# A change to a kernel

A Trainium2 kernel in raw Bass. Each change is traced through the code before it is run; then its result is given, and at the end why.

## The inputs

From the reference program:

~~~python
D_MODEL = 1024
BATCH = 1
SEQ = 256
DEPTH = 1
CHUNK = 64
Q_BLOCK = 128
SB_HEADS = 8
SB_HEAD_DIM = 64
DA_HEADS = 4
DA_HEAD_DIM = 64
SB_WIDTH = SB_HEADS * SB_HEAD_DIM
DA_WIDTH = DA_HEADS * 2 * DA_HEAD_DIM
IN_WIDTH = 3 * SB_WIDTH + 3 * DA_WIDTH
N_BRANCH = 2
ROPE_THETA = 500000.0
ROPE_DIM = DA_HEAD_DIM // 4
D_FF = ((8 * D_MODEL // 3 + 255) // 256) * 256
EPS = 1e-6
NEG_INF = -1e30
DEPTH_2 = 2
N_A = DEPTH_2 // 2
N_B = DEPTH_2 - N_A
RMS_EPS = 1e-6
FOX_HEADS = 16
FOX_HEAD_DIM = D_MODEL // FOX_HEADS
FOX_WIDTH = FOX_HEADS * FOX_HEAD_DIM
MLA_HEADS = 16
MLA_NOPE = 64
MLA_ROPE = 32
MLA_V = 64
KV_RANK = 4 * MLA_V
Q_RANK = 12 * MLA_V
ROPE_THETA_2 = 10000.0
D_FF_2 = ((8 * D_MODEL // 3 + 255) // 256) * 256
_drawn_inputs = setup_inputs
def setup_inputs(seed=0):
    out = dict(first_inputs(seed))
    for name, value in second_inputs(seed + 1).items():
        if name != "x":
            out[name + "_2"] = value
    return out
def setup_inputs(seed=0):
    import zlib
    import numpy as np
    out = dict(_drawn_inputs(seed))
    spreads = {}
    factors = {'g_q': 4.433,
     'g_k': 5.702,
     'lam_q1': 8.0,
     'lam_k2': 2.751,
     'g_sub': 4.644,
     'b_gate': 8.0,
     'g_ffn': 3.568,
     'attn_norm_2': 6.24,
     'ffn_norm_2': 3.477,
     'kv_norm_2': 8.0,
     'ckv_norm_2': 8.0,
     'cq_norm_2': 8.0,
     'final_norm_2': 2.785}
    for name, (base, spread) in spreads.items():
        noise = np.random.default_rng([zlib.crc32(name.encode()), seed]).standard_normal(out[name].shape)
        drawn = base * np.exp(spread * noise) if base else spread * noise
        out[name] = __import__('jax').numpy.asarray(drawn.astype(out[name].dtype))
    for name, factor in factors.items():
        out[name] = (out[name] * factor).astype(out[name].dtype)
    return out
~~~

## The kernel

This version passes the check below. Parts that the changes do not touch are left out, as marked.

~~~python
from contextlib import ExitStack
import numpy as np
import concourse.bass as bass
from concourse import mybir
P = 128
TOK = 256
D = 1024
NC = D // P
DFF = ((8 * D // 3 + 255) // 256) * 256
NG = DFF // 256
SLAB = 1024
SLOTS = 6
# ... lines 13 to 18 stand in the diff
NORMS = 7
LAMBDA_INIT = 0.2
TWO_PI = (6.28125, 0.0019350051879882812, 3.0199157663e-07)
SB, DA, GATE, BRANCH, WOUT, FFN1 = 0, 12, 24, 40, 48, 56
FOX = FFN1 + 6 * NG
FOXO = FOX + 24
FFN2 = FOXO + 8
DQ = FFN2 + 6 * NG
KVA = DQ + 6
G0 = KVA + 3
UK = G0 + 3
UV = UK + 2
GAP = UV + 2
UQ = GAP + 1
MLAO = UQ + 9
FFN3 = MLAO + 8
NSLAB = FFN3 + 6 * NG
V_GAIN = 0
V_BGATE = 64
V_CKV = 80
V_CQ = 82
V_GQ = 88
V_GK = 89
V_GSUB = 90
V_LAM = 91
V_BF = V_LAM + 256
V_WF = V_BF + 16
V_END = V_WF + 128
C_ID = 0
C_ONES = 128
C_PAIR = 256
C_ROT = 384
C_TRI = 512
C_NEG = 640
C_TRIF = 768
C_MCHUNK = 1024
C_MCAUSAL = 1408
C_COS = 1792
C_SIN = 2048
C_COLS = 2304
C_END = 2307
SB_AT = {DA + 3 * c: c for c in range(4)}
DA_AT = {GATE + 1 + 3 * h: h for h in range(4)}
FOX_AT = {FOX + s: k for k, s in enumerate((6, 8, 10, 12, 15, 17, 21, 23))}
MLA_STEPS = "V0 V1 R1 A1 B1 R2 A2 B2 R3 A3 B3".split()
MLA_ROWS = len(MLA_STEPS)
MLA_AT = {2 * k: k for k in range(8)}
MLA_LAST = 14
def trunk(nc, xT_d, slab_d, vec_d, con_d, pos_d, out_d):
    f32, f32r, i32 = mybir.dt.float32, mybir.dt.float32r, mybir.dt.int32
    ALU, ACT = mybir.AluOpType, mybir.ActivationFunctionType
    with ExitStack() as ctx:
        def sb(name, shape, dt=f32):
            return ctx.enter_context(nc.sbuf_tensor(name, shape, dt))
        def sem(name):
            return ctx.enter_context(nc.semaphore(name))
# ... lines 75 to 79 left out
        a_hi, a_lo = a_pair[:, :, 0:TOK], a_pair[:, :, TOK:2 * TOK]
# ... lines 81 to 88 left out
        sq = sb("sq", [P, 2 * TOK])
# ... lines 90 to 92 left out
        sumsq = sb("sumsq", [P, TOK])
# ... lines 94 to 100 left out
        bank = [ctx.enter_context(nc.psum_tensor(f"bank{i}", [P, 512], f32)) for i in range(8)]
        def span(t, a, n):
            return t[:, a:a + n]
# ... lines 104 to 106 left out
        sb_v = span(arena, 2048, 1024).rearrange("p (t n) -> p t n", t=2)
        da_q, da_k = chunks(arena, 3072, 4), chunks(arena, 4096, 4)
        da_v = span(arena, 5120, 1024).rearrange("p (t n) -> p t n", t=2)
        gates = chunks(arena, 6144, 16)
        fox_q, fox_k = chunks(arena, 0, 8), chunks(arena, 2048, 8)
        fox_v = span(arena, 4096, 2048).rearrange("p (t n) -> p t n", t=2)
        mla_q, mla_k = chunks(arena, 0, 16), chunks(arena, 4096, 16)
        mla_v = span(arena, 8192, 2048).rearrange("p (t n) -> p t n", t=2)
        eps_v = span(arena, 8192, TOK)
        k_rope = span(arena, 3840, TOK)
# ... lines 117 to 121 left out
        sp_hi, sp_lo = (span(arena_r, at, 1024).rearrange("p (e n) -> p e n", e=2) for at in (4096, 5120))
        osq_hi, osq_lo = span(arena_r, 4096, TOK), span(arena_r, 5120, TOK)
        tri = span(arena_r, 6144, 2 * P)
        pick = sb("pick", [P, HEADS], f32r)
        decay = span(arena_r, 6144, 384)
# ... lines 127 to 130 left out
        wf = span(vec, V_WF, 128).rearrange("p (k h) -> p k h", h=HEADS)
        wf_split = sb("wf_split", [P, NC, 32], f32r)
        wf_hi, wf_lo = wf_split[:, :, 0:16], wf_split[:, :, 16:32]
        ident = span(con, C_ID, P)
        ones = span(con, C_ONES, P)
        eps = span(con, C_COLS, 1)
# ... lines 137 to 149 left out
        sum_done, r_ready, col_ready = sem("sum_done"), sem("r_ready"), sem("col_ready")
# ... lines 151 to 184 left out
        sq_made, sq_added, sq_first = sem("sq_made"), sem("sq_added"), sem("sq_first")
# ... lines 186 to 191 left out
        def latent(i):
            if i < 6:
                return span(vec, V_CQ + i, 1), cq_hi[:, i, :], cq_lo[:, i, :]
            return span(vec, V_CKV + i - 6, 1), ckv_hi[:, i - 6, :], ckv_lo[:, i - 6, :]
        def lat_bank(i):
            return half((4, 0, 1, 2)[i % 4], 0)
        def gain(m, c):
            return span(vec, V_GAIN + 8 * m + c, 1)
        def half(b, i):
            return bank[b][:, i * TOK:(i + 1) * TOK]
# ... lines 202 to 208 left out
        def soft_bank(g):
            if g < HEADS:
                return bank[4 if g % 2 else 6]
            k = (g - HEADS) // 2
            if g % 2:
                return bank[3 if 2 * k < MLA_ROWS else 4]
            return bank[6]
# ... lines 216 to 220 left out
        def da_pair(side, j):
            return span(arena, (3072, 4096)[side] + 2 * TOK * j, 2 * TOK)
        PAIR_SUMS = ((1, 0), (0, 0), (1, 1), (0, 1))
        def pair_bank(side, j):
            return bank[(1, 0)[side] if j else 3]
# ... lines 226 to 248 left out
        def add_index(m):
            return 7 * m + (6 if m > 4 else 0)
# ... lines 251 to 330 left out
            ffn_loads(FFN3, 1)
            for i, (c, count) in enumerate(OUT_PARTS[:-1]):
                sp.wait_ge(out_ready, i + 1)
                sp.dma_start(out_d[:, c:c + count, :], outT[:, c:c + count, :]).then_inc(out_done, 16)
            sp.wait_ge(out_done, 16 * len(OUT_PARTS))
        @block.tensor
        def _(pe):
            def mm(out, lhsT, rhs, start):
                return nc.tensor.matmul(out, lhsT, rhs, start=start, stop=True, skip_group_check=True)
            def by_weights(slot, col, out, x_hi, x_lo, start):
                hi, lo = w_hi[:, slot, col:col + P], w_lo[:, slot, col:col + P]
                mm(out, hi, x_hi, start)
                mm(out, hi, x_lo, False)
                return mm(out, lo, x_hi, False)
            def by_tokens(hi, lo, out, x_hi, x_lo, start):
                mm(out, x_hi, hi, start)
                mm(out, x_lo, hi, False)
                return mm(out, x_hi, lo, False)
            def first_column_slabs(n, outs, m):
                pe.wait_ge(lo_made, n + len(outs))
                def product(i, k, low):
                    slot, w = (n + i) % SLOTS, slice(k * P, k * P + P)
                    if low:
                        return mm(outs[i], w_hi[:, slot, w], a_lo[:, k, :], False)
                    mm(outs[i], w_hi[:, slot, w], a_hi[:, k, :], k == 0)
                    mm(outs[i], w_lo[:, slot, w], a_hi[:, k, :], False)
                for k in range(NC + 1):
                    if k < NC:
                        pe.wait_ge(ahi_ready, 8 * m + k + 1)
                        product(0, k, False)
                    if k:
                        if len(outs) == 2:
                            product(1, k - 1, False)
                        pe.wait_ge(alo_ready, 8 * m + k)
                        last = [product(i, k - 1, True) for i in range(len(outs))]
                for ins in last:
                    ins.then_inc(slab_done, 1)
            def very_first_slabs():
                for i, ks in ((0, range(0, 4)), (0, range(4, 6)), (1, range(0, 4)), (0, range(6, 8)), (1, range(4, 8))):
                    for k in ks:
                        if k == 0:
                            pe.wait_ge(half_lo[i], 1)
                        if k == 4:
                            pe.wait_ge(lo_made, i + 1)
                        pe.wait_ge(alo_ready, k + 1)
# ... lines 376 to 384 stand in the diff
                last.then_inc(slab_done, 1)
            def row_slab(n, slot, x_hi, x_lo, first, free={}, order=range(NC), between=None):
                pe.wait_ge(lo_made, n + 1)
                for c in order:
                    if c in free:
                        pe.wait_ge(*free[c])
                    if between and c == 2:
                        between()
                    last = by_weights(slot, c * P, acc(c), x_hi, x_lo, first and c % 2 == 0)
                last.then_inc(slab_done, 1)
            def last_rows(n, xs, hi_ready, lo_ready, head=4):
                def ended(c, last):
                    if c in (1, 3, 5):
                        last.then_inc(acc_done, 1)
                s0, s1 = n % SLOTS, (n + 1) % SLOTS
                x_hi, x_lo = xs[1]
                pe.wait_ge(*lo_ready[0])
                pe.wait_ge(lo_made, n + 1)
                for c in range(head):
                    by_weights(s0, c * P, acc(c), *xs[0], False)
                pe.wait_ge(*hi_ready[1])
                pe.wait_ge(lo_made, n + 2)
                for c in range(head):
                    mm(acc(c), w_hi[:, s1, c * P:c * P + P], x_hi, False)
                    mm(acc(c), w_lo[:, s1, c * P:c * P + P], x_hi, False)
                pe.wait_ge(*lo_ready[1])
                for c in range(head):
                    ended(c, mm(acc(c), w_hi[:, s1, c * P:c * P + P], x_lo, False))
                for c in range(head, NC):
                    for j, slot in enumerate((s0, s1)):
                        last = by_weights(slot, c * P, acc(c), *xs[j], False)
                        if c == NC - 1:
                            last.then_inc(slab_done, 1)
# ... lines 418 to 430 stand in the diff
                slot = n % SLOTS
                if c < 4:
                    if J:
                        pe.wait_ge(qk_taken, 4 * J + c - 3)
                    first = J in (0, 4) and c == 0
                    if first and J:
                        first_column_slabs(n, [half(QK_BANK[i], 0) for i in range(2)], m)
                    elif first:
                        very_first_slabs()
                    elif J not in (0, 4) or c != 1:
                        column_slab(n, slot, qk_half(J, c))
                    return
                pe.wait_ge(lo_made, n + 1)
                if J and c == 4:
                    pe.wait_ge(v_taken, J)
                if J == 3 and c == 4:
                    pe.wait_ge(q_factor, 1)
                for k in range(4):
                    w = slice(k * TOK, (k + 1) * TOK)
                    for t in range(2):
                        x = (slice(None), 4 * (c - 4) + k, slice(t * P, t * P + P))
                        last = by_tokens(w_hi[:, slot, w], w_lo[:, slot, w], half(V_BANK, t), a_hi[x], a_lo[x],
                                         c == 4 and k == 0 and t == 0)
                last.then_inc(slab_done, 1)
            def sb_scores(c):
                pe.wait_ge(qk_taken, 8)
                if c:
                    pe.wait_ge(a_exp, 2 * c)
                rows = (slice(0, 64), slice(64, 128))
                for e, r in enumerate(rows):
                    mm(bank[6 + e][:, 0:256], sb_k[r, c, 0:P], sb_q[r, c, :], True)
                for e, r in enumerate(rows):
                    mm(bank[6 + e][:, 256:384], sb_k[r, c, P:TOK], sb_q[r, c, P:TOK], False).then_inc(z_done, 1)
            def sb_between(c):
                if c == 0:
                    pe.wait_ge(tri_made, 1)
                    pe.wait_ge(pad_clear, 2)
                for e in range(2):
                    b = bank[6 + e]
                    pe.wait_ge(sp_low, 2 * c + e + 1)
                    for part in (sp_hi, sp_lo):
                        mm(b[:, 0:384], tri[:, 0:P], part[:, e, 0:384], False)
                    for part in (sp_hi, sp_lo):
                        last = mm(b[:, 128:384], tri[:, P:2 * P], part[:, e, 256:512], False)
                    last.then_inc(incl_done, 1)
# ... lines 476 to 490 left out
            def da_norm_sum(i):
# ... lines 492 to 495 left out
                if side:
                    mm(pair_bank(side, j)[:, :], con[:, C_PAIR:C_PAIR + P], sq[:, :], True).then_inc(pair_sum, 1)
                    return
                pe.wait_ge(k_factor, j + 1)
                for c in range(2):
                    for t in range(2):
                        last = mm(pair_bank(side, j)[:, 4 * c + t:4 * c + t + 3:2], sq[:, c * TOK + t * P:c * TOK + t * P + P],
                                  con[:, C_PAIR:C_PAIR + P:64], True)
                last.then_inc(pair_sum, 1)
            def da_scores(h):
# ... lines 506 to 508 left out
                for e in range(2):
                    r = slice(64 * e, 64 * e + 64)
                    mm(bank[6 + e][:, 0:128], da_q[r, h, 0:P], da_k[r, h, 0:P], True)
                    last = mm(bank[6 + e][:, 128:384], da_q[r, h, P:TOK], da_k[r, h, :], False)
# ... lines 513 to 517 left out
            def da_turn(h):
# ... lines 519 to 521 left out
                turn(soft_p[:, 0, :], bank[0]).then_inc(dt_done, 1)
# ... lines 523 to 555 left out
                if k == 4:
                    pe.wait_ge(uk_taken, 2)
                pe.wait_ge(s_taken, HEADS + 2 * k)
                for g in (2 * k, 2 * k + 1):
                    for out, of_q, of_k in TILES:
                        last = mm(soft_bank(HEADS + g)[:, out], mla_q[:, g, of_q], mla_k[:, g, of_k], out.start == 0)
                    last.then_inc(s_done, 1)
            def turned(g):
                pe.wait_ge(p_ready, g + 1)
                if g:
                    pe.wait_ge(t_taken, g)
                turn(soft_p[:, g % 2, :], bank[7]).then_inc(t_done, 1)
            def outputs(k):
                if k < 8:
                    pe.wait_ge(v_taken, 4 + k // 2 + 1)
                pe.wait_ge(t_taken, 2 * k + 2)
                if k:
                    pe.wait_ge(o_lo, k)
                pair_values(fox_v if k < 8 else mla_v, k % 8, half(5, 0), o_done)
            def attend(n):
                for at, steps in ((SB_AT, {3: sb_values, 0: sb_scores, 2: sb_between}),
                                  (DA_AT, {0: da_scores, 2: da_turn, 3: da_values, 5: da_out_sum})):
                    for lag, step in steps.items():
                        if n - lag in at:
                            step(at[n - lag])
                if n - 3 in FOX_AT:
                    outputs(FOX_AT[n - 3])
                if n in FOX_AT:
                    fox_scores(FOX_AT[n])
                if n - 1 in FOX_AT:
                    turned(2 * FOX_AT[n - 1])
                if n - 2 in FOX_AT:
                    turned(2 * FOX_AT[n - 2] + 1)
            def mla_attend(n):
                if n == MLA_LAST + 2:
                    outputs(15)
                elif n - 3 in MLA_AT and n != MLA_LAST + 3:
                    if n == 3:
                        pe.wait_ge(uv_taken, 2)
                    outputs(8 + MLA_AT[n - 3])
                if n == MLA_LAST + 1:
                    turned(HEADS + 14)
                elif n - 2 in MLA_AT and n != MLA_LAST + 2:
                    turned(HEADS + 2 * MLA_AT[n - 2])
                if n in MLA_AT:
# ... lines 601 to 609 stand in the diff
                last.then_inc(slab_done, 1)
            def ff(p):
                return ff_hi[:, p, :], ff_lo[:, p, :]
            def ffn_round(f, base, i, last=False):
                n, q = base - 1 + 6 * i, 22 * f + 2 * i
                slot = [(base - 1 + c) % SLOTS for c in range(6)]
                for p in range(2):
                    pe.wait_ge(gu_taken, q + p - 1)
                    wide_slab(n + 3 * p, slot[3 * p], bank[4 + 2 * p])
                    pe.wait_ge(ff_made, q + p - 1)
                    if last and p:
                        column_slab(n + 4, slot[4], half(7, 0))
                    else:
                        wide_slab(n + 3 * p + 1, slot[3 * p + 1], bank[5 + 2 * p])
                    if p == 0:
                        pe.wait_ge(fflo_ready, q)
                        row_slab(n + 2, slot[2], *ff(1), False)
                if last:
                    last_rows(n + 5, [ff(0), ff(1)],
                              *([(done, q + 1), (done, q + 2)] for done in (ffhi_ready, fflo_ready)))
                    return
                pe.wait_ge(fflo_ready, q + 1)
                row_slab(n + 5, slot[5], *ff(0), False)
            def ffn(f, base):
                q = 22 * f
# ... lines 635 to 642 stand in the diff
                row_slab(base + 4, (base + 4) % SLOTS, *ff(0), True)
                with pe.Fori(1, NG - 1) as i:
                    ffn_round(f, base, i)
                ffn_round(f, base, NG - 1, last=True)
            def rows_out(base, xs, hi_ready, lo_ready, free={}, head=4):
                for c in range(NC - 2):
                    pe.wait_ge(*lo_ready(c))
                    row_slab(base + c, (base + c) % SLOTS, *xs(c), c == 0, {} if c else free)
                    attend(base + c)
                for n in range(base + NC - 2, base + NC + 2):
                    attend(n)
                last_rows(base + NC - 2, *([of(NC - 2), of(NC - 1)] for of in (xs, hi_ready, lo_ready)), head)
            pe.wait_ge(warm_ready, 1)
            for _ in range(WARM):
                mm(half(7, 0), soft_t[:, 0, 0:P], soft_t[:, 0, 0:TOK], True)
            for J in range(2):
                for c in range(6):
                    n = SB + 6 * J + c
                    qkv_slab(J, c, n, 0)
                    if n == 4:
                        norm_sum(0)
            for J in range(2, 4):
                for c in range(6):
                    n = DA + 6 * (J - 2) + c
                    qkv_slab(J, c, n, 0)
                    if J == 3 and c in (0, 2):
                        da_norm_sum(c // 2)
                    attend(n)
            for c in range(16):
                n = GATE + c
                if c >= 2:
                    pe.wait_ge(g_taken, c - 1)
                else:
                    pe.wait_ge(qk_taken, 16)
                column_slab(n, n % SLOTS, half(GATE_BANK[c % 2], 0))
                if c < 2:
                    da_norm_sum(2 + c)
                attend(n)
            for s in range(8):
                n, (j, side) = BRANCH + s, branch(s)
                if s == 0:
                    pe.wait_ge(sbo_lo, 4)
                    pe.wait_ge(g_taken, 15)
                if s == 1:
                    pe.wait_ge(ds_taken, 4)
                if s == 4:
                    pe.wait_ge(do_lo, 4)
                if s % 4 >= 2:
                    pe.wait_ge(branch_taken, s - 1)
                pe.wait_ge(lo_made, n + 1)
                hi, lo, b = (ob_hi, ob_lo, branch_bank(s)) if side else (oa_hi, oa_lo, branch_bank(s))
                for e in range(2):
                    for k in range(4):
                        last = by_weights(n % SLOTS, k * TOK + e * P, half(b, e), hi[:, k, :], lo[:, k, :], k == 0)
                last.then_inc(slab_done, 1)
                attend(n)
            rows_out(WOUT, lambda c: (b_hi[:, c, :], b_lo[:, c, :]), lambda c: (mhi_ready, c // 2 + 1),
                     lambda c: (mlo_ready, c // 2 + 1), head=2)
            ffn(0, FFN1)
            for J in range(4, 8):
                for c in range(6):
                    n = FOX + 6 * (J - 4) + c
                    qkv_slab(J, c, n, 2)
                    if n == FOX + 1:
                        pe.wait_ge(wf_ready, 1)
                        for k in range(NC):
                            mm(bank[7][0:32, TOK:2 * TOK], wf_split[:, k, :], a_hi[:, k, :], k == 0)
                            last = mm(bank[7][0:32, TOK:2 * TOK], wf_split[:, k, :], a_lo[:, k, :], False)
                        last.then_inc(f_raw, 1)
                    if n == FOX + 2:
                        norm_sum(2)
                    if n == FOX + 4:
                        pe.wait_ge(f_turned, 1)
                        for t in range(2):
                            last = nc.tensor.transpose(bank[7][:, 32 * t:32 * t + 32],
                                                       tmp[0:32, 0, t * P:(t + 1) * P], ident[0:32, 0:32])
                        last.then_inc(f_done, 1)
                    if n == FOX + 5:
                        pe.wait_ge(f_ready, 1)
                        out = bank[7][0:16, 256:512]
                        mm(bank[7][0:16, 128:256], forget[:, 64:80], con[:, C_TRIF:C_TRIF + P], True)
                        mm(out, forget[:, 64:80], con[:, C_TRIF:C_TRIF + TOK], True)
                        mm(out[:, P:TOK], forget[:, 80:96], con[:, C_TRIF:C_TRIF + P], False).then_inc(c_done, 1)
                    attend(n)
            rows_out(FOXO, lambda c: (fo_hi[:, c, :], fo_lo[:, c, :]), lambda c: (o_hi, c + 1),
                     lambda c: (o_lo, c + 1), free={0: (qk_taken, 32), 6: (v_taken, 8)})
            ffn(1, FFN2)
            for i in range(9):
                n = DQ + i
                if i >= 4:
                    pe.wait_ge(latlo_ready, i - 3)
# ... lines 734 to 744 stand in the diff
                    mm(half(7, 0), ones, sumsq[:, :], True).then_inc(latsum_done, 1)
            def keys_slab(e):
                m, banks = UK + e, kv_banks(e)
                if e:
                    pe.wait_ge(rope_ready, 2)
                else:
                    pe.wait_ge(latlo_ready, 8)
                pe.wait_ge(lo_made, m + 1)
                for k in range(2):
                    for c in range(4):
                        last = by_weights(m % SLOTS, 512 * k + P * c, half(banks[c // 2], c % 2),
                                          ckv_hi[:, k, :], ckv_lo[:, k, :], k == 0 and c % 2 == 0)
                last.then_inc(slab_done, 1)
            def values_slab(e):
                m, banks = UV + e - 2, kv_banks(e)
                pe.wait_ge(uk_taken, e - 1)
                if e == 3:
                    pe.wait_ge(uq_nope, 2)
                pe.wait_ge(lo_made, m + 1)
                for k in range(2):
                    for t in range(2):
                        w, x = slice(512 * k, 512 * k + 512), (slice(None), k, slice(t * P, t * P + P))
                        last = by_tokens(w_hi[:, m % SLOTS, w], w_lo[:, m % SLOTS, w],
                                         bank[banks[t]][:, :], ckv_hi[x], ckv_lo[x], k == 0)
                last.then_inc(slab_done, e - 1)
            def uq_step(step):
                n, out, pair = uq_slab(step), uq_bank(step), 2 * int(step[1]) + (step[0] == "B")
                if step == "R0":
                    pe.wait_ge(latlo_ready, 6)
                elif step[0] == "R":
                    pe.wait_ge(uk_taken, 2)
                    pe.wait_ge(uq_rotated, int(step[1]))
                elif pair < 2:
                    pe.wait_ge(ff_made, 22 * 2)
                elif pair < 5:
                    pe.wait_ge(uv_taken, (1, 1, 2)[pair - 2])
                else:
                    pe.wait_ge(uq_nope, 2 * pair - 4)
                pe.wait_ge(lo_made, n + 1)
                for b in range(6):
                    last = by_weights(n % SLOTS, b * P, out, cq_hi[:, b, :], cq_lo[:, b, :], b == 0)
                last.then_inc(slab_done, 1)
            uq_step("R0")
            pe.wait_ge(sq_added, add_index(5))
            pe.wait_ge(latr_ready, 1)
            mm(half(7, 0), ones, sumsq[:, :], True).then_inc(latsum_done, 1)
# ... lines 791 to 800 left out
            for c in range(NC):
                pe.wait_ge(o_lo, 8 + c + 1)
                n, hi, lo = MLAO + c, mo_hi[:, c, :], mo_lo[:, c, :]
                if c == 0:
                    row_slab(n, n % SLOTS, hi, lo, True, {0: (uq_nope, 12), 2: (uq_nope, 14), 4: (uq_nope, 16),
                                                          6: (s_taken, HEADS + 12)}, (0, 1, 2, 3, 6, 7, 4, 5))
                elif c < NC - 1:
                    row_slab(n, n % SLOTS, hi, lo, False,
                             between=(lambda: turned(HEADS + 15)) if MLA_ROWS + c == MLA_LAST + 2 else None)
                else:
                    pe.wait_ge(lo_made, n + 1)
                    for out in range(NC):
                        last = by_weights(n % SLOTS, out * P, acc(out), hi, lo, False)
# ... lines 814 to 819 left out
            for i, pair in enumerate((sumsq[:, :], sq[:, 0:TOK])):
                pe.wait_ge(fin_added, i + 1)
                mm(half(7, 0), ones, pair, i == 0)
            pe.wait_ge(pool_added, 1)
            mm(half(7, 0), ones, sq[:, TOK:2 * TOK], False)
            for c in (6, 7):
                pe.wait_ge(fin_squared, c + 1)
                last = mm(half(7, 0), ones, squared[:, c, :], False)
            last.then_inc(sum_done, 1)
        @block.scalar
        def _(act):
# ... lines 831 to 835 left out
            def split_hi(n, slot, turn):
                act.wait_ge(loaded[slot], 16 * (turn + 1))
                nc.scalar.activation(w_hi[:, slot, :], stage[:, slot, :], ACT.Copy).then_inc(hi_made, 1)
            def next_hi(n):
                m = n + SLOTS
                if m < NSLAB:
                    act.wait_ge(slab_done, n + 1)
                    act.wait_ge(loaded[m % SLOTS], 16 * (m // SLOTS + 1))
                    if m in UQ_STEP:
# ... lines 845 to 848 left out
                        hi, raw = uq_packed(w_hi, step), uq_raw(step)
                    else:
                        cols = (slice(None), m % SLOTS, slice(0, 8 if m == GAP else SLAB))
                        hi, raw = w_hi[cols], stage[cols]
                    nc.scalar.activation(hi, raw, ACT.Copy).then_inc(hi_made, 1)
            def inverse_rms(out, sums, count):
                chain(nc.scalar.activation(out, sums, ACT.Ln, scale=1.0 / count, bias=eps[0:out.shape[0], :]))
# ... lines 856 to 862 left out
            def square(x, index):
                if index >= 2:
                    act.wait_ge(sq_added, index - 1)
                nc.scalar.activation(sq[:, (index % 2) * TOK:(index % 2 + 1) * TOK], x, ACT.Square
                                     ).then_inc(sq_made, 1)
            def squares(m, chunks_):
                for c in chunks_:
                    if c == 0:
                        nc.scalar.activation(sumsq[:, :], xT[:, c, :], ACT.Square).then_inc(sq_first, 1)
                    else:
                        square(xT[:, c, :], add_index(m) + c - 1)
            def norm_start(m):
                for c in range(NC):
                    act.wait_ge(x_ready, 8 * (m - 1) + c + 1)
                    nc.scalar.activation(a_hi[:, c, :], xT[:, c, :], ACT.Copy, scale=gain(m, c)
                                         ).then_inc(ahi_ready, 1)
                    squares(m, (c,))
            def norm_end(m):
                act.wait_ge(sum_done, m + 1)
# ... lines 882 to 890 left out
            def latent_split(i):
                raw, (g, hi, _) = lat_bank(i), latent(i)
# ... lines 893 to 895 left out
                if i in (0, 6):
                    nc.scalar.activation(sumsq[:, :], raw, ACT.Square).then_inc(sq_first, 1)
                else:
                    square(raw, add_index(5) - 6 + (i - 1 if i < 6 else 5))
                nc.scalar.activation(hi, raw, ACT.Copy, scale=g).then_inc(lathi_ready, 1)
            def sb_log(c):
                for e in range(2):
                    act.wait_ge(z_done, 2 * c + e + 1)
                    t = soft_s[:, e, :]
                    chain(nc.scalar.activation(t, bank[6 + e][:, 0:384], ACT.Abs))
# ... lines 906 to 912 left out
            def sb_exp(c):
                for e in range(2):
                    act.wait_ge(incl_done, 2 * c + e + 1)
                    nc.scalar.activation(soft_t[:, e, :], bank[6 + e][:, 0:384], ACT.Exp).then_inc(a_exp, 1)
# ... lines 917 to 928 left out
            def da_turned(h):
                act.wait_ge(dt_done, h + 1)
                nc.scalar.activation(soft_t[:, h % 2, :], bank[0][:, 0:384], ACT.Copy).then_inc(dt_taken, 1)
# ... lines 932 to 953 left out
            def turned(g):
                act.wait_ge(t_done, g + 1)
                nc.scalar.activation(soft_t[:, g % 2, :], bank[7][:, 0:384], ACT.Copy).then_inc(t_taken, 1)
# ... lines 957 to 1027 left out
            def ffn_round(f, base, i, last=False):
                for c in range(5 if last else 6):
                    n, slot, q, p = base - 1 + 6 * i + c, (base - 1 + c) % SLOTS, 22 * f + 2 * i + c // 3, c // 3
# ... lines 1031 to 1040 left out
                    if not last or n + SLOTS < NSLAB:
                        act.wait_ge(slab_done, n + 1)
                        split_hi(n + SLOTS, slot, i + (base - 1 + c) // SLOTS + 1)
# ... lines 1044 to 1059 left out
            def x_hi(c):
                nc.scalar.activation(a_hi[:, c, :], xT[:, c, :], ACT.Copy, scale=gain(0, c)).then_inc(ahi_ready, 1)
# ... lines 1062 to 1080 left out
            def pair_squares(i):
                side, j = PAIR_SUMS[i]
                act.wait_ge(qk_taken, 16 if j else 12)
                nc.scalar.activation(sq[:, :], da_pair(side, j), ACT.Square).then_inc(pair_sq, 1)
# ... lines 1085 to 1110 left out
            def gates_out(c):
                act.wait_ge(g_taken, c + 2)
                for i in (c, c + 1):
                    nc.scalar.activation(gates[:, i, :], gates[:, i, :], ACT.Sigmoid, bias=span(vec, V_BGATE + i, 1)
# ... lines 1115 to 1143 left out
            for n in range(FOX, FOXO):
# ... lines 1145 to 1152 left out
                if n == FOX + 5:
                    act.wait_ge(c_done, 1)
                    act.wait_ge(pick_ready, 4)
                    for r in (0, 64):
                        last = nc.scalar.activation(decay[r:r + 16, :], bank[7][0:16, 128:512], ACT.Copy)
# ... lines 1158 to 1186 left out
            def values_out(e):
                act.wait_ge(slab_done, UV + e - 1)
                act.wait_ge(latcol_ready, 1)
                for t in range(2):
                    last = nc.scalar.activation(mla_v[:, t, 512 * (e - 2):512 * (e - 1)],
                                                bank[kv_banks(e)[t]][:, :], ACT.Copy, scale=r_col[:, t:t + 1])
# ... lines 1193 to 1237 left out
        def _(dve):
# ... lines 1239 to 1247 left out
            def minus_hi(out, a, hi):
                return nc.vector.tensor_tensor(out, a, hi.bitcast(f32), ALU.subtract)
            def split_lo(n, slot):
                dve.wait_ge(hi_made, n + 1)
                minus_hi(w_lo[:, slot, :], stage[:, slot, :], w_hi[:, slot, :]).then_inc(lo_made, 1)
# ... lines 1253 to 1263 left out
            def scaled_lo(out, x, g, hi):
                return nc.vector.scalar_tensor_tensor(out, x, g, hi.bitcast(f32), ALU.mult, ALU.subtract)
# ... lines 1266 to 1273 left out
            def norm_start(m, last_slab):
                def low(c):
                    dve.wait_ge(ahi_ready, 8 * m + c + 1)
                    scaled_lo(a_lo[:, c, :], xT[:, c, :], gain(m, c), a_hi[:, c, :]).then_inc(alo_ready, 1)
# ... lines 1278 to 1305 left out
            def sb_softplus(c):
                for e in range(2):
                    dve.wait_ge(z_log, 2 * c + e + 1)
                    chain(nc.vector.scalar_tensor_tensor(soft_p[:, e, :], bank[6 + e][:, 0:384], 0.0,
# ... lines 1310 to 1324 left out
            def da_max(h):
# ... lines 1326 to 1328 left out
                for e in range(2):
                    for t, cols in enumerate(TILES):
                        last = masked_max(2 * e + t, bank[6 + e], C_MCHUNK, soft_s[:, e, :], cols)
# ... lines 1332 to 1378 left out
            def out_low(k):
                hi, lo = (fo_hi, fo_lo) if k < 8 else (mo_hi, mo_lo)
                dve.wait_ge(o_hi, k + 1)
                minus_hi(lo[:, k % 8, :], half(5, 0), hi[:, k % 8, :]).then_inc(o_lo, 1)
# ... lines 1383 to 1506 left out
            def x_lo(c):
                dve.wait_ge(ahi_ready, c + 1)
                scaled_lo(a_lo[:, c, :], xT[:, c, :], gain(0, c), a_hi[:, c, :]).then_inc(alo_ready, 1)
# ... lines 1510 to 1515 left out
            def lambdas():
                dve.wait_ge(in_vec, 16)
                for e in range(2):
                    q, k = (span(vec, V_LAM + 128 * e + 64 * i, 64) for i in range(2))
# ... lines 1520 to 1523 left out
                nc.vector.tensor_scalar(g_sub, span(vec, V_GSUB, 1), 1.0 - LAMBDA_INIT, None, ALU.mult)
# ... lines 1525 to 1543 left out
            chain(nc.vector.tensor_scalar(g_k, span(vec, V_GK, 1), 0.125, None, ALU.mult))
# ... lines 1545 to 1561 left out
            def rotated(side, j):
# ... lines 1563 to 1565 left out
                else:
                    dve.wait_ge(pair_sq, 2 * j + 2)
                    last = nc.vector.scalar_tensor_tensor(x, x, span(vec, V_GQ, 1), table(C_COS), ALU.mult, ALU.mult)
# ... lines 1569 to 1606 left out
            for s in range(8):
# ... lines 1608 to 1615 left out
                times(gated, bank[branch_bank(s)][:, :].rearrange("p (c t) -> p c t", t=TOK), gated
# ... lines 1617 to 1639 left out
            for n in range(FOX, FOXO):
# ... lines 1641 to 1647 left out
                if n == FOX + 4:
                    dve.wait_ge(f_raw, 1)
                    column(3)
                    times(tmp[0:32, 0, :], bank[7][0:32, TOK:2 * TOK], rB[0:32, :]).then_inc(f_turned, 1)
                if n == FOX + 5:
                    dve.wait_ge(f_done, 1)
                    for part in range(2):
                        for t in range(2):
                            out = forget[:, 16 * t:16 * t + 16]
                            last = nc.vector.tensor_tensor(
                                out, bank[7][:, 32 * t + 16 * part:32 * t + 16 * part + 16],
                                out if part else span(vec, V_BF, 16), ALU.add)
# ... lines 1660 to 1668 left out
                if n == FOX + 5:
                    dve.wait_ge(chi_ready, 1)
                    for a in (0, 64):
                        minus_hi(decay[a + 32:a + 48, :], bank[7][0:16, 128:512], decay[0:16, :]
# ... lines 1673 to 1683 left out
            for i in range(9):
# ... lines 1685 to 1688 left out
                if i == 2:
                    dve.wait_ge(sum_done, 5)
                    nc.vector.tensor_scalar(eps_v, half(7, 0), EPS / D, EPS * EPS, ALU.mult, ALU.add
                                            ).then_inc(epsv_ready, 1)
                for j in {0: (), 1: (0, 1), 8: ()}.get(i, (i,)):
                    g, hi, lo = latent(j)
                    dve.wait_ge(lathi_ready, j + 1)
                    scaled_lo(lo, lat_bank(j), g, hi).then_inc(latlo_ready, 1)
# ... lines 1697 to 1700 left out
                if i == 8:
                    b = lat_bank(8)
# ... lines 1703 to 1710 left out
            def keys_out(e):
                dve.wait_ge(latr_ready, 2)
                dve.wait_ge(slab_done, UK + e + 1)
                for c in (0, 2):
                    src = bank[kv_banks(e)[c // 2]]
# ... lines 1716 to 1753 left out
            def add_squares(c, out):
                dve.wait_ge(fin_squared, c + 2)
                nc.vector.tensor_tensor(out, squared[:, c, :], squared[:, c + 1, :], ALU.add).then_inc(fin_added, 1)
            for c in range(NC):
                residual(6, c, NSLAB - 1)
                if c == 3:
                    add_squares(0, sumsq[:, :])
                if c == 5:
                    add_squares(2, sq[:, 0:TOK])
# ... lines 1763 to 1767 left out
            dve.wait_ge(r_ready, 7)
            for c, count in OUT_PARTS:
                times(outT[:, c:c + count, :], gained[:, c:c + count, :],
                      rB[:, :].unsqueeze(1).to_broadcast([P, count, TOK])).then_inc(out_ready, 1)
        @block.gpsimd
        def _(pool):
            def below(t):
                t = t.rearrange("p (b t) -> p b t", b=3)[:, 0:3:2, :]
                return nc.gpsimd.affine_select(out=t, in_=t, compare_op=ALU.is_gt, fill=0.0, base=0,
                                               pattern=[[0, 2], [1, P]], channel_multiplier=-1)
            def add_squares(start, count, first):
                pool.wait_ge(sq_first, first)
                for i in range(start, start + count):
                    pool.wait_ge(sq_made, i + 1)
                    if i:
                        pool.wait_ge(sq_added, i)
                    nc.gpsimd.tensor_tensor(sumsq[:, :], sumsq[:, :], sq[:, (i % 2) * TOK:(i % 2 + 1) * TOK],
                                            ALU.add).then_inc(sq_added, 1)
            nc.gpsimd.memset(soft_t[:, 0, 0:TOK], 0.0).then_inc(warm_ready, 1)
            add_squares(0, 7, 1)
            nc.gpsimd.memset(tmp[:, 0:4, :], 0.0).then_inc(swap_clear, 1)
            nc.gpsimd.memset(g_swapped, 0.0).then_inc(g_clear, 1)
            for part in (sp_hi, sp_lo):
                nc.gpsimd.memset(part[:, :, 384:512].bitcast(f32), 0.0).then_inc(pad_clear, 1)
            for c in range(4):
                for e in range(2):
                    pool.wait_ge(a_exp, 2 * c + e + 1)
                    below(soft_t[:, e, :]).then_inc(a_masked, 1)
            for h in range(4):
                pool.wait_ge(osq_made, h + 1)
                if h == 0:
                    pool.wait_ge(pair_sum, 4)
                nc.gpsimd.tensor_tensor(sq[:, 0:TOK], o_raw[:, h % 2, :], o_raw[:, h % 2, :], ALU.mult).then_inc(osq_full, 1)
                pool.wait_ge(osq_full, h + 1)
                pool.wait_ge(do_taken, h + 1)
                nc.gpsimd.tensor_tensor(osq_lo, sq[:, 0:TOK], osq_hi.bitcast(f32), ALU.subtract).then_inc(osq_low, 1)
            for m in range(1, 5):
                add_squares(add_index(m), 7, m + 1)
                if m == 1:
                    pool.wait_ge(slab_done, WOUT + NC)
                    nc.gpsimd.memset(decay[:, :].bitcast(f32), 0.0)
                    nc.gpsimd.memset(pick[:, :].bitcast(f32), 0.0).then_inc(pick_clear, 1)
                    pool.wait_ge(pick_clear, 1)
                    for a in range(0, P, 32):
                        nc.gpsimd.tensor_copy(pick[a:a + 16, :], ident[a:a + 16, a:a + 16]).then_inc(pick_ready, 1)
                        pool.wait_ge(pick_ready, a // 32 + 1)
            add_squares(add_index(5) - 6, 5, 6)
            add_squares(add_index(5) - 1, 1, 7)
            add_squares(add_index(5), 6, 8)
            pool.wait_ge(fin_squared, 6)
            nc.gpsimd.tensor_tensor(sq[:, TOK:2 * TOK], squared[:, 4, :], squared[:, 5, :], ALU.add).then_inc(pool_added, 1)
def _constants():
    con = np.zeros((P, C_END), np.float32)
    p, f = np.arange(P)[:, None], np.arange(P)[None, :]
    con[:, C_ID:C_ID + P] = p == f
    con[:, C_ONES:C_ONES + P] = 1
    con[:, C_PAIR:C_PAIR + P] = p // 64 == f // 64
    half = ROPE_DIM // 2
    for m in range(P):
        if m % 64 < half:
            con[m + half, C_ROT + m] = -1
        elif m % 64 < ROPE_DIM:
            con[m - half, C_ROT + m] = 1
    con[:, C_TRI:C_TRI + P] = -1.0 * (p >= f)
    con[:, C_NEG:C_NEG + P] = -1
    con[:, C_TRIF:C_TRIF + P] = -8.0 * (p <= f)
    con[:, C_TRIF + P:C_TRIF + TOK] = -8
    for at, seen in ((C_MCHUNK, f // 64 <= p // 64), (C_MCAUSAL, f <= p)):
        for b in (0, 2):
            con[:, at + b * P:at + (b + 1) * P] = np.where(seen, 0, -1e30)
    inv = np.float32(500000.0) ** (-np.arange(0, ROPE_DIM, 2, dtype=np.float32) / np.float32(ROPE_DIM))
    ang = (np.arange(TOK, dtype=np.float32)[None, :] * inv[:, None]).astype(np.float32)
    con[:, C_COS:C_COS + TOK] = 1
    for m in range(P):
        if m % 64 < ROPE_DIM:
            con[m, C_COS:C_COS + TOK] = np.cos(ang[m % half])
            con[m, C_SIN:C_SIN + TOK] = np.sin(ang[m % half])
    con[:, C_COLS] = EPS
    inv = np.float32(10000.0) ** (-np.arange(0, 16, dtype=np.float32) * np.float32(2.0) / np.float32(32))
    con[64:, C_COLS + 1] = np.tile(inv, 4)
    con[64:, C_COLS + 2] = np.repeat([1, 1, -1, 1], 16)
    return con
def _slabs(a):
    def blocks(w, k, n):
        return w.reshape(k, P, n).transpose(1, 0, 2).reshape(P, k * n)
    def cols(w, n0):
        return blocks(w[:, n0:n0 + P], 8, P)
    def qkv(w, at, width, j):
        q, k, v = at + 256 * j, at + width + 256 * j, at + 2 * width + 256 * j
        yield from (cols(w, q), cols(w, q + P), cols(w, k), cols(w, k + P))
        yield from (blocks(w[512 * e:512 * e + 512, v:v + 256], 4, 256) for e in range(2))
    def rows(w):
        return [w[P * c:P * c + P] for c in range(NC)]
    def ffn(gate, up, down):
        for i in range(NG):
            for p in range(2):
                yield from (cols(gate, 256 * i + P * p), cols(up, 256 * i + P * p))
# ... lines 1865 to 1921 left out
~~~

## The check

Each version is built for the chip and then run in the instruction-level simulator with its race detector on. The run must end, and the outputs must be finite and agree with the reference within bounds. A version can fail by a data race, a semaphore race, a deadlock, NaN or inf, wrong values, a read of memory that it has not written, or a refusal by the build. The simulator fills memory that was never written with NaN and refuses most reads of bytes that still belong to an earlier tile.

## Change 1, to the kernel above

~~~diff
--- before.py
+++ after.py
@@ -13,6 +13,7 @@
 LAG = 2
 HALF = SLAB // 2
 WARM = 6
+SUM_AT = 2
 EPS = 1e-6
 ROPE_DIM = 16
 HEADS = 16
@@ -376,9 +377,11 @@
                         last = by_weights(i, k * P, half(QK_BANK[i], 0), a_hi[:, k, :], a_lo[:, k, :], k == 0)
                     if ks[-1] == 7:
                         last.then_inc(slab_done, 1)
-            def column_slab(n, slot, out, hi=a_hi, lo=a_lo, kv=False):
+            def column_slab(n, slot, out, hi=a_hi, lo=a_lo, kv=False, sums=None):
                 pe.wait_ge(lo_made, n + 1)
                 for k in range(NC):
+                    if sums and k == SUM_AT:
+                        norm_sum(sums)
                     if kv:
                         pe.wait_ge(blo_ready, k + 1)
                     last = by_weights(slot, k * P, out, hi[:, k, :], lo[:, k, :], k == 0)
@@ -418,13 +421,6 @@
                     ended(c, last)
             def norm_sum(m):
                 pe.wait_ge(in_con, 16)
-                if m == 5:
-                    last = add_index(m) + 6
-                    pe.wait_ge(sq_added, last)
-                    mm(half(7, 0), ones, sumsq[:, :], True)
-                    pe.wait_ge(sq_made, last + 1)
-                    mm(half(7, 0), ones, span(sq, last % 2 * TOK, TOK), False).then_inc(sum_done, 1)
-                    return
                 pe.wait_ge(sq_added, add_index(m) + 7)
                 mm(half(7, 0), ones, sumsq[:, :], True).then_inc(sum_done, 1)
             def qkv_slab(J, c, n, m):
@@ -601,9 +597,11 @@
                     mla_scores(MLA_AT[n])
                 if n - 2 in MLA_AT and n != MLA_LAST + 2:
                     turned(HEADS + 2 * MLA_AT[n - 2] + 1)
-            def wide_slab(n, slot, out):
+            def wide_slab(n, slot, out, sums=None):
                 pe.wait_ge(lo_made, n + 1)
                 for k in range(NC):
+                    if sums and k == SUM_AT:
+                        norm_sum(sums)
                     w = slice(k * P, k * P + P)
                     mm(out[:, :], w_hi[:, slot, w], a_pair[:, k, :], k == 0)
                     last = mm(out[:, 0:TOK], w_lo[:, slot, w], a_hi[:, k, :], False)
@@ -635,8 +633,9 @@
                 if f:
                     pe.wait_ge(ff_made, q)
                 first_column_slabs(base, [half(4, 0), half(5, 0)], 2 * f + 1)
-                norm_sum(2 * f + 1)
-                wide_slab(base + 2, (base + 2) % SLOTS, bank[6])
+                if f == 0:
+                    norm_sum(1)
+                wide_slab(base + 2, (base + 2) % SLOTS, bank[6], 2 * f + 1 if f else None)
                 pe.wait_ge(r_ready, 2 * f + 2)
                 wide_slab(base + 3, (base + 3) % SLOTS, bank[7])
                 pe.wait_ge(fflo_ready, q + 1)
@@ -734,11 +733,9 @@
                 if i == 0:
                     first_column_slabs(n, [lat_bank(0), lat_bank(1)], 4)
                 elif 2 <= i < 6:
-                    column_slab(n, n % SLOTS, lat_bank(i))
+                    column_slab(n, n % SLOTS, lat_bank(i), sums=4 if i == 2 else None)
                 elif i >= 6:
                     column_slab(n, n % SLOTS, lat_bank(i), b_hi, b_lo, kv=i == 6)
-                if i == 1:
-                    norm_sum(4)
                 if i == 6:
                     pe.wait_ge(sq_added, add_index(5) - 1)
                     pe.wait_ge(epsv_ready, 1)
~~~

### Trace

1. Hunks in order.
 - Constants: adds `SUM_AT = 2`.
 - `column_slab`: new argument `sums`. At k == 2 it calls `norm_sum(sums)`, which touches `in_con`, `sq_added`, `sumsq`, bank 7 columns 0 to 255 and `sum_done`.
 - `norm_sum`: the branch `if m == 5` goes, with its waits on `sq_added` and `sq_made`, its second matmul from `sq`, and its early return.
 - `wide_slab`: the same `sums` argument.
 - `ffn`: `norm_sum(1)` stays ahead of the slab for f == 0. For other f, 2f+1 is handed to the wide slab into `bank[6]`.
 - Latent loop: `norm_sum(4)` moves from after i == 1 into slab i == 2.

2. Names and truth tests. `norm_sum` is defined after `column_slab`, but it is looked up at call time, after its own definition. The values passed for `sums` are 3, 5 and 4, or None. None of the numbers is 0, so `if sums and k == SUM_AT` fires once in an 8-trip loop, at k = 2. The two new call sites reach it: `column_slab(n, n % SLOTS, lat_bank(i), sums=4 if i == 2 else None)`, and the fifth line of `ffn`.

3. Does the sum in mid-slab harm the open accumulation? In `ffn` the slab goes to `bank[6]`, with first_mm at k == 0. The norm sum starts a group in `half(7, 0)`. The Trainium skill states that first_mm clears the written-bits of the output's own 2 KiB bank over the quadrants written, so bank 6 keeps its bits. For i == 2, `lat_bank(2)` is `half((4, 0, 1, 2)[2], 0)`, which is bank 1. Again that is not bank 7. The partial sums survive.

4. Is bank 7 free at the later point? After the wide slab into bank 6 comes `pe.wait_ge(r_ready, 2 * f + 2)` and then the slab into `bank[7]`. That write stands behind a wait on the factor that comes from the sum, and its place relative to the sum is unchanged. In the latent loop the next printed bank 7 matmul is at i == 6, behind `pe.wait_ge(epsv_ready, 1)`, which DVE raises from its read of `half(7, 0)` after `dve.wait_ge(sum_done, 5)`. That read is therefore closed on both sides.

5. Can `sumsq` be overwritten before the later read in the latent loop? ACT's `latent_split(0)` writes `sumsq[:, :]` by Square. Its waits are in lines 893 to 895, which are left out. In the old code the norm sum came after both `slab_done` increments of `first_column_slabs`, so those counts could not have ordered the write. A wait on `sum_done` 5, or on a later slab count such as DQ + 3, would still cover the read: the Trainium skill says matmuls complete in program order, and the sum now lies inside slab DQ + 2. The printed lines show no fault, though they do not show the wait either.

6. Does moving the sum behind `pe.wait_ge(lo_made, n + 1)` make a cycle? For i == 2 that is `lo_made` ≥ DQ + 3. The hi half of slab DQ + 2 follows slab DQ - 4, by `m = n + SLOTS`, and DQ - 4 lies in the previous feed-forward. Its lo half follows `hi_made`. If DVE makes it before its wait for `sum_done` 5, there is no cycle. The DVE lines 1685 to 1688 are left out, so the exact position is not printed. For f == 1 the needed slab is base + 2, loaded after slab base - 4, also earlier. Nothing printed ties it to the sum.

7. Now the removed branch. `norm_sum(m)` for every m is
 `pe.wait_ge(sq_added, add_index(m) + 7)`, then one matmul over `sumsq`. The index is `7 * m + (6 if m > 4 else 0)`.
 - m = 0: wait for 7. Pool runs `add_squares(0, 7, 1)`, indices 0 to 6, so the count reaches 7.
 - m = 3: index 21, wait for 28. Pool's loop `for m in range(1, 5)` adds 21 to 27, so the count reaches 28.
 - m = 4: index 28, wait for 35. Pool adds 28 to 34, so the count reaches 35.
 - m = 5: index 35 + 6 = 41, wait for 48.

8. What does Pool add for the rest of the run? Each trip of `add_squares` raises `sq_added` by one.
 - `add_squares(add_index(5) - 6, 5, 6)`: indices 35 to 39, count 40.
 - `add_squares(add_index(5) - 1, 1, 7)`: index 40, count 41.
 - `add_squares(add_index(5), 6, 8)`: `range(41, 47)`, indices 41 to 46, count 47.
 After that Pool waits for `fin_squared` and makes `sq[:, TOK:2 * TOK]` under `pool_added`, not `sq_added`. So the printed increments end at 47.

9. Is 47 enough, or is the eighth chunk's square added elsewhere? ACT's `squares(5, ...)` makes c = 0 into `sumsq` and c = 1 to 7 at indices 41 to 47. Index 47 is never folded in by Pool. The old branch covered exactly this: `last = add_index(m) + 6` is 47, then `pe.wait_ge(sq_added, last)`, then a second matmul on `sq` half 47 % 2 = 1 after `sq_made` ≥ 48. Pool's count of 6 matched that. The diff does not touch the Pool block, so the count of 6 remains while the wait asks for 7 more than 41. ACT's own wait for index 47 is `sq_added` ≥ 46, so ACT does not stall first.

10. Is `norm_sum(5)` reached? The sole generator is `ffn(2, FFN3)`. Its call is among the lines left out, but `ffn_loads(FFN3, 1)`, the old `m == 5` branch, and Pool's `add_squares(add_index(5), 6, 8)` all require it. There f = 2, `2 * f + 1 if f else None` gives 5, and the call comes at k = 2 of the slab into `bank[6]`. PE waits there for `sq_added` ≥ 48 with the count held at 47.

11. Can anything release it? Pool's next wait, `fin_squared` 6, belongs to the final residual, which needs the third feed-forward's matmuls from PE. ACT's `norm_end(5)` needs `sum_done` 6, which only the stalled `norm_sum(5)` gives. Nothing left running raises `sq_added`. The wait is for ever on every schedule.

12. Weighing. The moves of `norm_sum(3)` and `norm_sum(4)` show no printed fault. The deletion of the m == 5 branch leaves PE waiting for 48 where Pool stops at 47, and this is certain. Had the wait passed, the sum would have missed one chunk, but the hang comes first. The forecast is a deadlock in the third feed-forward.

Verdict before the run: it deadlocks (chance of passing: 3 in 100).

### Result

The version deadlocked.

~~~text
DeadlockException: Deadlock detected!
simulate(): machine quiescent with 39 timeline(s) still parked — deadlock:
  core 0 I-5291: parked on SemWait { wait: SyncWait { sync_type: semaphore, id: 232, ant_name: Some("sq_added"), wait_mode: sem_ge_imm, wait_value: Some(48), wait_reg: None }, receive_overhead_ns: 29 }
  core 0 I-7077: parked on SemWait { wait: SyncWait { sync_type: semaphore, id: 128, ant_name: Some("sum_done"), wait_mode: sem_ge_imm, wait_value: Some(6), wait_reg: None }, receive_overhead_ns: 8 }
~~~

## Trying a fix

Steps 7 to 11 found this. The wait on "sq_added" for 48 is that of `norm_sum(5)`; Pool stops at 47. The wait on "sum_done" for 6 matches `act.wait_ge(sum_done, m + 1)` at m = 5. Pool must fold in index 47, which keeps the uniform `norm_sum`.

~~~diff
--- before.py
+++ after.py
@@ -1811,5 +1811,5 @@
             add_squares(add_index(5) - 6, 5, 6)
             add_squares(add_index(5) - 1, 1, 7)
-            add_squares(add_index(5), 6, 8)
+            add_squares(add_index(5), 7, 8)
             pool.wait_ge(fin_squared, 6)
             nc.gpsimd.tensor_tensor(sq[:, TOK:2 * TOK], squared[:, 4, :], squared[:, 5, :], ALU.add).then_inc(pool_added, 1)
~~~

Pool now adds indices 41 to 47, so `sq_added` reaches 48 and `sumsq` holds all eight squares. `sq_made` reaches 48 from ACT's seven squares, as the deleted branch required. Later writes of `sumsq` and `sq` come after the third feed-forward, and Pool's own write of the upper half follows its last add. The remaining risk is a left-out line or a race in the moved sums that the hang hid; the moved waits themselves were evidently passed. Chance of passing: 90 in 100.

The patched version passed the check.

The run confirms that the 48th increment was the missing one, and shows no fault behind the hang; the patched version was not run on a chip. The patch cures the fault and keeps the whole change. Like the change, it does without the direct sum of the last square from `sq` on PE, which now waits for Pool's add. The other place to mend is `norm_sum`, by putting its `m == 5` branch back.

## Why change 1 failed

The deciding rule is arithmetic from the code: a wait must not ask for more increments than are issued. Before the change, the `if m == 5` branch of `norm_sum` protected these lines. It asked for no more than Pool's six adds gave and took the last square straight from `sq` by a second matmul. A chip would hang too: no engine issues the missing increment.

The trace in hindsight. Steps 7 to 11 decided it, and they hold; the message shows both waits that steps 10 and 11 predicted. Step 5 (the wait before ACT's `sumsq` write) and step 6 (DVE's place relative to `sum_done` 5) rested on left-out lines. Step 10 inferred the call `ffn(2, FFN3)`, which is not printed; the parked wait confirms that `norm_sum(5)` was reached. Step 2 misplaces one call, without effect on the verdict: `wide_slab(base + 2, ...)` is the seventh line of the body of `ffn`, not the fifth. The moves of the sums for m = 3 and m = 4 stayed open in the trace. The patched version keeps them and passes, which settles them for the simulator only.

To carry over. When a special case of a consumer's wait is deleted so that a general formula applies, recount the producer's increments on the other engine for that case, here `add_index(5) + 7` against the counts passed to `add_squares`.
